# A change to a kernel

A Trainium2 kernel in Tile for eight cores. Each change is traced through the code before it is run; then its result is given, and at the end why.

## The inputs

From the reference program:

~~~python
D_MODEL = 1024
BATCH = 1
SEQ = 512
DEPTH = 2
CHUNK = 64
N_MIXERS = 2
FOX_HEADS = 16
FOX_HEAD_DIM = D_MODEL // FOX_HEADS
FOX_Q_BLOCK = 128
FOX_IN = 3 * D_MODEL + FOX_HEADS
GLA_HEADS = 4
GLA_KEY_DIM = D_MODEL // 2
GLA_VAL_DIM = D_MODEL
GLA_DK = GLA_KEY_DIM // GLA_HEADS
GLA_DV = GLA_VAL_DIM // GLA_HEADS
GLA_GATE_RANK = 16
GLA_GATE_TAU = 16.0
GLA_IN = 2 * GLA_KEY_DIM + GLA_VAL_DIM + GLA_GATE_RANK + GLA_VAL_DIM
D_FF = 4 * D_MODEL
EPS = 1e-6
N_FOX_LAYERS = (DEPTH + 1) // 2
N_GLA_LAYERS = DEPTH // 2
kernel_name = 'fox_gla_hybrid_trunk'
_drawn_inputs = setup_float32
def setup_float32(seed: int = 0) -> dict:
    key = jax.random.key(0)
    ks = jax.random.split(key, 14)
    D = D_MODEL
    nrm = jax.random.normal
    x = nrm(ks[0], (BATCH, SEQ, D), jnp.float32)
    fox_w_in = nrm(ks[1], (N_FOX_LAYERS, D, FOX_IN), jnp.float32) * D ** -0.5
    fox_b_f = jax.random.uniform(ks[2], (N_FOX_LAYERS, FOX_HEADS), jnp.float32, 0.0, 3.0)
    fox_w_out = nrm(ks[3], (N_FOX_LAYERS, D, D), jnp.float32) * D ** -0.5
    gla_w_in = nrm(ks[4], (N_GLA_LAYERS, D, GLA_IN), jnp.float32) * D ** -0.5
    gla_w_gate_up = nrm(ks[5], (N_GLA_LAYERS, GLA_GATE_RANK, GLA_KEY_DIM), jnp.float32) * GLA_GATE_RANK ** -0.5
    gla_b_gate = 0.1 * nrm(ks[6], (N_GLA_LAYERS, GLA_KEY_DIM), jnp.float32)
    gla_norm_g = 1.0 + 0.05 * nrm(ks[7], (N_GLA_LAYERS, GLA_DV), jnp.float32)
    gla_w_out = nrm(ks[8], (N_GLA_LAYERS, GLA_VAL_DIM, D), jnp.float32) * GLA_VAL_DIM ** -0.5
    mlp_w_up = nrm(ks[9], (DEPTH, D, D_FF), jnp.float32) * D ** -0.5
    mlp_w_down = nrm(ks[10], (DEPTH, D_FF, D), jnp.float32) * D_FF ** -0.5
    norm_mix_g = 1.0 + 0.05 * nrm(ks[11], (DEPTH, D), jnp.float32)
    norm_mlp_g = 1.0 + 0.05 * nrm(ks[12], (DEPTH, D), jnp.float32)
    norm_final_g = 1.0 + 0.05 * nrm(ks[13], (D,), jnp.float32)
    return {'x': x, 'fox_w_in': fox_w_in, 'fox_b_f': fox_b_f, 'fox_w_out': fox_w_out,
            'gla_w_in': gla_w_in, 'gla_w_gate_up': gla_w_gate_up, 'gla_b_gate': gla_b_gate,
            'gla_norm_g': gla_norm_g, 'gla_w_out': gla_w_out,
            'mlp_w_up': mlp_w_up, 'mlp_w_down': mlp_w_down,
            'norm_mix_g': norm_mix_g, 'norm_mlp_g': norm_mlp_g, 'norm_final_g': norm_final_g}
def setup_float32(seed=0):
    import zlib
    import numpy as np
    out = dict(_drawn_inputs(seed))
    spreads = {}
    factors = {'gla_b_gate': 2.983, 'gla_norm_g': 3.142}
    for name, (base, spread) in spreads.items():
        noise = np.random.default_rng([zlib.crc32(name.encode()), seed]).standard_normal(out[name].shape)
        drawn = base * np.exp(spread * noise) if base else spread * noise
        out[name] = __import__('jax').numpy.asarray(drawn.astype(out[name].dtype))
    for name, factor in factors.items():
        out[name] = (out[name] * factor).astype(out[name].dtype)
    return out
def setup_inputs():
    return {k: jnp.asarray(v).astype(jnp.bfloat16) for k, v in setup_float32(0).items()}
~~~

## The kernel

This version passes the check below. Parts that the changes do not touch are left out, as marked.

~~~python
import numpy as np
from concourse import mybir
import concourse.bass as bass
AF = mybir.ActivationFunctionType
OP = mybir.AluOpType
AX = mybir.AxisListType
BF = mybir.dt.bfloat16
F32 = mybir.dt.float32
U16 = mybir.dt.uint16
D = 1024
KT = 8
NCH = 4
T = 128
TC = 16
EPS = 1e-6
NEG = -1.0e30
ALL = ("core_a", "core_b", "hbm")
INF = 1e9
BIG = 5.0e34
def input_shard_spec():
    return {
        "fox_b_f": (None, ALL),
# ... lines 23 to 33 left out
    ident = (p == f).astype(np.float32)
# ... lines 35 to 46 left out
class _Op:
    def __init__(self, alts, out, ins, dma=None):
        self.alts, self.out, self.ins, self.dma = alts, out, ins, dma
def _n(ap):
    s = 1
    for v in list(ap.shape)[1:]:
        s *= int(v)
    return s
# ... lines 55 to 74 left out
    def __init__(self, name, eng, psum):
        self.name, self.eng, self.psum = name, eng, psum
# ... lines 77 to 85 left out
    def __init__(self, shape, dt, name, need):
        self.shape, self.dt, self.name, self.need = shape, dt, name, need
class _Wait:
    def __init__(self, flag):
        self.flag = flag
class _Stream:
    def __init__(self, gen, prio):
        self.gen, self.prio, self.item = gen, prio, None
class _Sched:
# ... lines 95 to 97 left out
        self.flags, self.live = set(), []
        self.dma = 0.0
        self.psum, self.names = psum, banknames
        self.banks = {i: 0.0 for i in range(8)}
        self.held = {}
        self.cur = None
    def key(self, ap):
        return ap.tensor.name
# ... lines 106 to 157 left out
    def free(self, *tiles):
        for t in tiles:
            k = t[:].tensor.name
            b = self.held.pop(k)
            self.banks[b] = max(self.used.get(k, {"x": 0.0}).values()) + 0.15
    def do(self, item):
        if isinstance(item, _Wait):
            return None
        if isinstance(item, _Bank):
            b = min(self.banks, key=lambda i: self.banks[i])
            del self.banks[b]
            t = self.psum.tile(item.shape, item.dt, name=item.name, tag=f"b{b}")
# ... lines 170 to 174 left out
        return None
    def spawn(self, gen, prio):
        s = _Stream(gen, prio)
        prev, self.cur = self.cur, s
        try:
            s.item = next(gen)
            self.live.append(s)
        except StopIteration:
            pass
        self.cur = prev
    def run(self):
        while self.live:
            es = [(self.est(s.item), s) for s in self.live]
            m = min(e for e, _ in es)
            assert m < INF, "streams wait for each other"
            s = min((q for q in es if q[0] <= m + 0.01), key=lambda q: q[1].prio)[1]
            self.cur = s
            r = self.do(s.item)
            try:
                s.item = s.gen.send(r)
            except StopIteration:
                self.live.remove(s)
def kernel(tc, ins, outs):
    nc = tc.nc
    ET = mybir.EngineType
    with tc.manual_schedule(engines={ET.PE, ET.Activation, ET.DVE, ET.Pool, ET.SP}):
        _body(tc, nc, ins, outs)
def _body(tc, nc, ins, outs):
    out = outs[0]
    x = ins["x"]
    pe, dve, act, sp, pool = nc.tensor, nc.vector, nc.scalar, nc.sync, nc.gpsimd
    banks = set()
    isps = lambda ap: ap.tensor.name in banks
    P_, V_, A_, G_ = (_Eng(n, e, isps) for n, e in (("pe", pe), ("dve", dve), ("act", act), ("pool", pool)))
    SYNC = mybir.DependencyInfo(mybir.DependencyClass.Sync, mybir.DependencyReason.DATA)
    def copy(o, i):
        op = A_.copy(o, i)
        op.alts += V_.tensor_copy(o, i).alts
        return op
    def copy3(o, i):
        op = copy(o, i)
        op.alts += G_.tensor_copy(o, i).alts
        return op
    def mul(o, i, s):
        op = A_.mul(o, i, s)
        op.alts += V_.tensor_scalar(o, i, s, None, OP.mult).alts
        return op
    class _Either:
        def __getattr__(self, meth):
            def call(*a, **k):
                op = getattr(V_, meth)(*a, **k)
                op.alts += getattr(G_, meth)(*a, **k).alts
                return op
            return call
    E_ = _Either()
    tab = _const_table()
    NTAB = tab.shape[1]
    tab_d = nc.inline_tensor(tab, name="ctab")
    NA = 146
    sb = tc.sbuf_pool(name="sb", bufs=1)
    ps = tc.psum_pool(name="ps", bufs=1)
    with sb as sb, ps as ps:
        sd = _Sched(ps, banks)
        def bank(shape, dt, name, *need):
            return _Bank(shape, dt, name, list(need))
        xs = sb.tile([T, D], BF, name="xs")
        sp.dma_start(out=xs[:], in_=x[0, 0:T, :])
        pid = sp.partition_id()
        act.preload_act_table_set("natural_log_exp_and_others")
        ctab = sb.tile([128, NTAB], U16, name="ctab_sb")
        act.dma_start(out=ctab[:, 0:NA], in_=tab_d[:, 0:NA])
        gl = sb.tile([16, 128], BF, name="gl")
        act.dma_start(out=gl[:], in_=ins["norm_mix_g"].rearrange("l (k p) -> (l k) p", p=128))
        wi = ins["fox_w_in"]
        wfq = [sb.tile([128, KT, 128], BF, name=f"wfq{j}") for j in range(3)]
        wfr = sb.tile([128, KT, 2], BF, name="wfr")
        xo = sb.tile([TC, NCH, D], BF, name="xo")
        def load_fox(j):
            sp.dma_start(out=wfq[j][:], in_=wi[0, :, bass.ds(pid * 128 + j * D, 128)].rearrange("(k p) c -> p k c", p=128))
        load_fox(2)
        sp.dma_start(out=xo[:], in_=x[0].rearrange("(c r t) d -> r t c d", c=NCH, t=TC)[bass.ds(pid, 1), :, :, :].squeeze(0))
        load_fox(0)
        load_fox(1)
        sp.dma_start(out=wfr[:], in_=wi[0, :, bass.ds(pid * 2 + 3 * D, 2)].rearrange("(k p) c -> p k c", p=128))
        bf2 = sb.tile([1, 2], BF, name="bf2")
        sp.dma_start(out=bf2[:], in_=ins["fox_b_f"][:, :])
        sp.dma_start(out=ctab[:, NA:], in_=tab_d[:, NA:])
        glb = sb.tile([25, 128], BF, name="glb")
        sp.dma_start(out=glb[0:16, :], in_=ins["norm_mlp_g"].rearrange("l (k p) -> (l k) p", p=128))
        sp.dma_start(out=glb[16:24, :], in_=ins["norm_final_g"].rearrange("(k p) -> k p", p=128))
        sp.dma_start(out=glb[24:25, :], in_=ins["gla_norm_g"][:, :])
        paced = []
        def load(dst, src, big=True, hold=None):
            n = 2 if len(paced) < 4 else 1
            prev = paced[-n] if big and len(paced) >= n else None
            size = _n(dst) * 2 * 128
            dur = size / 170e3 if _n(dst[:, 0:1]) == 128 else size / 330e3
            def fire():
                d = sp.dma_start(out=dst, in_=src)
                if hold is not None:
                    tc.add_manual_dep(d.ins, hold.res.ins.name, SYNC, reason="first exchanges go ahead of the weights")
                if prev is not None:
                    tc.add_manual_dep(d.ins, prev.res.ins.name, SYNC, reason="pace the weight loads")
                return d
            op = _Op([("sp", fire, 0.4)], dst, [prev.out] if prev else ([hold.out] if hold else []),
                     dma=(0.6, dur if big else 0.2, 1.2))
            if big:
                paced.append(op)
            return op
        wfo = sb.tile([128, D], BF, name="wfo")
        sp.dma_start(out=wfo[:], in_=ins["fox_w_out"][0, :, :])
        wup = [[sb.tile([128, 4, 512], BF, name=f"wup{l}{q}") for q in range(2)] for l in range(2)]
        wdn = [[sb.tile([128, 2, D], BF, name=f"wdn{l}{q}") for q in range(2)] for l in range(2)]
        def load_mlp(l, hold=None):
            u = ins["mlp_w_up"][l, :, :].rearrange("(k p) c -> p k c", p=128)
            d = ins["mlp_w_down"][l, :, :].rearrange("(k p) c -> p k c", p=128)
            for q in range(2):
                yield load(wup[l][q][:], u[:, q * 4:(q + 1) * 4, :], hold=hold)
            for q in range(2):
                yield load(wdn[l][q][:], d[:, q * 2:(q + 1) * 2, :])
            sd.flags.add(("wm", l))
        gi = ins["gla_w_in"]
        headi = pid // 2
        wg = [sb.tile([128, KT, 128], BF, name=f"wg{j}") for j in range(4)]
        wz = sb.tile([128, KT, 16], BF, name="wz")
        gu = sb.tile([16, 128], BF, name="gu")
        gub = sb.tile([1, 128], BF, name="gub")
        wgo = sb.tile([128, D], BF, name="wgo")
        def loads(hold):
            yield from load_mlp(0, hold)
            yield load(wz[:], gi[0, :, 2048:2064].rearrange("(k p) c -> p k c", p=128), False)
            yield load(gu[:], ins["gla_w_gate_up"][0, :, :], False)
            yield load(gub[:], ins["gla_b_gate"][:, :], False)
            sd.flags.add("wz")
            for j, off in [(1, headi * 128 + 512), (0, headi * 128), (3, pid * 128 + 1024), (2, pid * 128 + 2064)]:
                yield load(wg[j][:], gi[0, :, bass.ds(off, 128)].rearrange("(k p) c -> p k c", p=128))
            yield load(wgo[:], ins["gla_w_out"][0, :, :])
            sd.flags.add("wg")
            yield from load_mlp(1)
        F = lambda a: a.bitcast(F32)
        cb16 = lambda o, n: ctab[:, o:o + n].bitcast(BF)
        ident = cb16(0, 128)
        stack = cb16(128, 16)
        nm = sb.tile([128, 2], F32, name="nm")
# ... lines 319 to 321 left out
        pairm = cb16(NA + 256, 128)
        gmask = sb.tile([128, 128], U16, name="gmask")
        rst = sb.tile([128, 128], F32, name="rst")
        onesb = sb.tile([128, 128], BF, name="onesb")
        onesf = sb.tile([128, 128], F32, name="onesf")
        epst = sb.tile([128, 1], F32, name="epst")
        epsg = sb.tile([128, 1], F32, name="epsg")
        wfp = sb.tile([128, KT, 128], BF, name="wfp")
        bfr = sb.tile([1, 128], BF, name="bfr")
        qa = [[sb.tile([128, T], BF, name=f"qa{h}{c}") for c in range(NCH)] for h in range(2)]
        ka = [[sb.tile([128, T], BF, name=f"ka{h}{c}") for c in range(NCH)] for h in range(2)]
        vx = [sb.tile([128, 3, 64], BF, name=f"vx{c}") for c in range(NCH)]
        mz = [sb.tile([128, 128], BF, name=f"mz{c}") for c in range(NCH)]
        at = [sb.tile([128, 128], BF, name=f"at{c}") for c in range(NCH)]
        kz = [sb.tile([128, 2, 128], BF, name=f"kz{c}") for c in range(NCH)]
        fc = [sb.tile([128, T], F32, name=f"fc{c}") for c in range(NCH)]
        gT = sb.tile([128, 16], F32, name="gT")
        gT2 = sb.tile([128, 25], F32, name="gT2")
        fb = sb.tile([128, 2], F32, name="fb")
        gb = sb.tile([128, 1], F32, name="gb")
        wc = sb.tile([128, KT, 128], BF, name="wc")
        wzT = sb.tile([16, KT, 128], BF, name="wzT")
        S = sb.tile([128, 128], F32, name="S")
        sk2 = [sb.tile([128, TC], BF, name=f"sk2{c}") for c in range(NCH)]
        pool.memset(onesb[:], 1.0)
        pool.memset(epst[:], EPS)
        pool.memset(epsg[:], EPS * 128)
        pool.memset(bfr[:], 0.0)
        pool.memset(F(wfp[:]), 0.0)
        pool.memset(onesf[:], 1.0)
        hn0 = sb.tile([128, KT, T], BF, name="hn0")
        hres = [sb.tile([128, KT, TC], F32, name=f"h{c}") for c in range(NCH)]
        PW = 1026
        parts, recvs, mys, alls = {}, {}, {}, {}
        for b in range(4):
            for c in range(NCH):
                recvs[b, c] = recvs[0, c] if b == 3 else sb.tile([128, PW if b == 2 else D], BF, name=f"recv{b}{c}")
        for b in range(5):
            for c in range(0 if b else 1, NCH):
                mys[b, c] = sb.tile([128, KT, TC], BF, name=f"my{b}{c}")
                alls[b, c] = sb.tile([128, KT, 128] if b == 4 else [128, 8, KT, TC], BF, name=f"all{b}{c}")
        so = [t[:] for (b, c), t in recvs.items() if b < 3] + [t[:] for t in alls.values()]
        GCOL = {1: (gT2, 0), 2: (gT, 8), 3: (gT2, 8), 4: (gT2, 16)}
        for c in range(NCH):
            for h, (b, mb) in enumerate(((64, 96), (96, 64))):
                pool.memset(F(qa[h][c][64:128, :]), 0.0)
                pool.memset(F(ka[h][c][64:128, :]), 0.0)
                pool.memset(qa[h][c][b:b + 3, :], 1.0)
# ... lines 370 to 374 left out
        for c in range(NCH):
            pool.memset(F(at[c][:]), 0.0)
            pool.memset(F(kz[c][:]), 0.0)
        def tmp(c, name, shape, dt, tag=None):
            return sb.tile(shape, dt, name=f"{name}_{c}", tag=f"{tag or name}_{c}")
        with tc.collective(replica_groups=[list(range(8))], shared_outs=so, sems=36) as cc:
            sems = list(cc.sems)
            def xchg(dst, src, **kw):
                def fire():
                    s = sems.pop(0)
                    inc = cc.remote_dma_broadcast_einops(dst, src, remote_sem=s, **kw)
                    cc.wait_inc(s, inc, acquire=[dst])
                return _Op([("pool", fire, 0.1)], dst, [src], dma=(0.35, 0.73, 0.2))
            def setup():
                pw = yield bank([128, T], F32, "pw")
                while sd.clk["pe"] < 9.0:
                    yield P_.matmul(pw[:], onesb[:], onesb[:], start=True, stop=True)
                sd.free(pw)
            def gains():
# ... lines 394 to 407 left out
            def gains2():
                pgl = yield bank([128, 25], BF, "pgl2", glb[:])
                yield P_.transpose(pgl[:], glb[:], ident[0:25, 0:25])
                yield V_.tensor_copy(gT2[:], pgl[:])
                sd.free(pgl)
                yield V_.tensor_copy(gmask[:], cb16(NA + 384, 128))
            def own():
                N = NCH * TC
# ... lines 416 to 419 left out
                sq0 = sb.tile([128, KT, N], BF, name="sq0")
                yield A_.activation(sq0[:], px[:], AF.Square)
                hg0 = sb.tile([128, KT, N], F32, name="hg0")
# ... lines 423 to 425 left out
                rs0 = sb.tile([128, N], F32, name="rs0")
# ... lines 427 to 436 left out
                sd.spawn(loads(op), (-9, 0))
                sd.cur.prio = (6, 0)
                for c in range(NCH):
                    yield copy(hres[c][:], px[:, :, c * TC:(c + 1) * TC])
                sd.free(px)
            def gateconst():
                yield _Wait("wz")
                pt = yield bank([16, KT, 128], BF, "pwz", wz[:])
                yield [P_.transpose(pt[:, k, :], wz[:, k, :], ident) for k in range(KT)]
                yield copy(wzT[:], pt[:])
                sd.free(pt)
                for q in range(2):
                    pw = yield bank([128, 4, 128], F32, "pwc", wzT[:])
                    yield [P_.matmul(pw[:, k, :], wzT[:, q * 4 + k, :], gu[:], start=True, stop=True) for k in range(4)]
                    yield copy(wc[:, q * 4:(q + 1) * 4, :], pw[:])
                    sd.free(pw)
                pb = yield bank([128, 1], F32, "pgb", gub[:])
                yield P_.matmul(pb[:], gub[:], onesb[0:1, 0:1], start=True, stop=True)
                yield V_.tensor_copy(gb[:], pb[:])
                sd.free(pb)
                sd.flags.add("gconst")
            def pre():
                a = sb.tile([128, 1], F32, name="ssa")
                b = sb.tile([128, 1], F32, name="ssb")
                sq = tmp(0, "sqa", [128, 512], BF, "ls")
                sv = tmp(0, "sqb", [128, 512], BF, "gmn")
                yield A_.activation(sq[:], xs[:, 0:512], AF.Square, accum_out=a[:])
                yield V_.scalar_tensor_tensor(sv[:], xs[:, 512:1024], 1.0, xs[:, 512:1024], OP.mult, OP.mult, accum_out=b[:])
                yield V_.tensor_tensor(a[:], a[:], b[:], OP.add)
                yield A_.activation(a[:], a[:], AF.Ln, bias=epst[:], scale=1.0 / D)
                yield A_.activation(a[:], a[:], AF.Exp, scale=-0.5)
                px = yield bank([128, KT, T], BF, "px", a[:])
                g4 = lambda k0, k1: V_.tensor_tensor(hn0[:, k0:k1, :], px[:, k0:k1, :],
                                                     gT[:, k0:k1].unsqueeze(2).to_broadcast([128, k1 - k0, T]), OP.mult)
                for q in range(2):
                    qs = slice(q * 512, (q + 1) * 512)
                    yield V_.tensor_scalar(xs[:, qs], xs[:, qs], a[:], None, OP.mult)
                    yield [P_.transpose(px[:, k, :], xs[:, k * 128:(k + 1) * 128], ident) for k in range(q * 4, q * 4 + 4)]
                for k in range(3):
                    yield A_.mul(hn0[:, k, :], px[:, k, :], gT[:, k:k + 1])
                yield g4(3, 8)
                sd.free(px)
                sd.flags.add(("hn", 0))
            def boundary(b, c, stage):
                p0 = sd.cur.prio
                sd.cur.prio = (-1, c)
                w = PW if b == 2 else D
                rv = recvs[b, c]
                yield xchg(rv[:], parts[b, c][:, 0:w], rearrange="R (S t) e -> S (R t) e")
                sk = stack
                if b == 2:
                    pq = yield bank([128, 1], F32, f"pq{c}", rv[:])
                    yield [P_.matmul(pq[:], pairm, rv[:, D + j:D + j + 1], start=(j == 0), stop=(j == 1)) for j in range(2)]
                    l1 = tmp(c, "l1", [128, 1], F32)
                    yield A_.activation(l1[:], pq[:], AF.Ln, bias=epsg[:], scale=1.0 / 256)
                    sd.free(pq)
                    yield A_.activation(l1[:], l1[:], AF.Exp, scale=-0.5)
                    sk = tmp(c, "sk", [128, TC], BF)
                    yield V_.tensor_scalar(sk[:], stack, l1[:], None, OP.mult)
                    sk = sk[:]
                elif b != 0:
                    sk = sk2[c][:]
                pr = yield bank([128, KT, TC], F32, f"pr{b}{c}", rv[:], sk)
                yield [P_.matmul(pr[:, k, :], rv[:, k * 128:(k + 1) * 128], sk, start=True, stop=True) for k in range(KT)]
                h = hres[c]
                yield V_.tensor_tensor(h[:], pr[:], h[:], OP.add)
                sd.free(pr)
                gt, g0 = GCOL[b + 1]
                gain = gt[:, g0:g0 + 8].unsqueeze(2).to_broadcast([128, KT, TC])
                my = mys[b + 1, c]
                if b in (0, 2):
                    yield V_.tensor_tensor(my[:], h[:], gain, OP.mult)
                    sd.spawn(rownorm(c), (stage, c))
                else:
                    sq = tmp(c, "sq", [128, KT, TC], BF)
                    yield V_.tensor_tensor(sq[:], h[:], h[:], OP.mult)
                    hg = tmp(c, "hg", [128, KT, TC], F32)
                    yield E_.tensor_tensor(hg[:], h[:], gain, OP.mult)
                    pss = yield bank([128, TC], F32, f"pss{b}{c}", sq[:])
                    yield [P_.matmul(pss[:], onesb[:], sq[:, k, :], start=(k == 0), stop=(k == KT - 1)) for k in range(KT)]
                    rs = tmp(c, "rs", [128, TC], F32)
                    yield A_.activation(rs[:], pss[:], AF.Ln, bias=epst[:], scale=1.0 / D)
                    sd.free(pss)
                    yield A_.activation(rs[:], rs[:], AF.Exp, scale=-0.5)
                    yield V_.tensor_tensor(my[:], hg[:], rs[:].unsqueeze(1).to_broadcast([128, KT, TC]), OP.mult)
                if b == 3:
                    pf = yield bank([128, 128], BF, f"pf{c}", my[:])
                    yield P_.transpose(pf[:], my[:].rearrange("p k t -> p (k t)"), ident)
                    ft = tmp(c, "ft", [128, 128], BF)
                    yield copy(ft[:], pf[:])
                    sd.free(pf)
                    yield xchg(alls[4, c][:], ft[:].rearrange_multi_partition("(k t) d -> k t d", k=8), repeat="R k t d -> S (R t) k d")
                else:
                    yield xchg(alls[b + 1, c][:], my[:], repeat="R p k t -> S p R k t")
                sd.cur.prio = (stage, c)
            def rownorm(c):
                sq = tmp(c, "sq", [128, KT, TC], BF)
                yield E_.tensor_tensor(sq[:], hres[c][:], hres[c][:], OP.mult)
                pss = yield bank([128, TC], F32, f"prn{c}", sq[:])
                yield [P_.matmul(pss[:], onesb[:], sq[:, k, :], start=(k == 0), stop=(k == KT - 1)) for k in range(KT)]
                rs = tmp(c, "rs", [128, TC], F32)
                yield A_.activation(rs[:], pss[:], AF.Ln, bias=epst[:], scale=1.0 / D)
                sd.free(pss)
                yield A_.activation(rs[:], rs[:], AF.Exp, scale=-1.0)
                yield E_.tensor_tensor(sk2[c][:], rs[:], stack, OP.mult)
            def new_part(b, c):
                if (b, c) not in parts:
                    parts[b, c] = sb.tile([128, PW], BF, name=f"part{b}{c}", tag=f"part{c}")
                return parts[b, c]
            def out_proj(b, c, lhs, w):
                pt = new_part(b, c)
                n = len(lhs)
                for hf in range(2):
                    po = yield bank([128, 512], F32, f"po{b}{c}{hf}", lhs[-1])
                    for f in range(n):
                        yield P_.matmul(po[:], lhs[f], w(f, hf), start=(f == 0), stop=(f == n - 1))
                    sd.spawn(evac(b, c, hf, po), sd.cur.prio)
                yield _Wait(("ev", b, c, 0))
                yield _Wait(("ev", b, c, 1))
            def evac(b, c, hf, po):
                yield copy(parts[b, c][:, hf * 512:(hf + 1) * 512], po[:])
                sd.free(po)
                sd.flags.add(("ev", b, c, hf))
            R = slice(64, 99)
            def fchain(c, pf):
                a = tmp(c, "fa", [128, T], F32, "rr")
                mn = tmp(c, "fmn", [128, T], F32, "bb")
                yield A_.activation(a[R, :], pf[R, :], AF.Abs, bias=fb[R, 0:1])
                yield A_.activation(mn[R, :], pf[R, :], AF.Relu, bias=fb[R, 1:2], scale=-1.0)
                sd.free(pf)
                yield A_.activation(a[R, :], a[R, :], AF.Exp, scale=-1.0)
                yield A_.activation(a[R, :], a[R, :], AF.Ln, bias=1.0)
                yield E_.tensor_tensor(a[R, :], a[R, :], mn[R, :], OP.add)
                if c:
                    yield _Wait(("c", c - 1))
                cn = fc[c]
                yield V_.tensor_tensor_scan(cn[R, :], onesf[R, :], a[R, :],
                                            0.0 if c == 0 else fc[c - 1][R, T - 1:T], OP.mult, OP.add)
                sd.flags.add(("c", c))
                hi = tmp(c, "fhi", [128, T], BF, "km")
                yield copy3(hi[R, :], cn[R, :])
                t1 = tmp(c, "ft1", [128, T], F32, "bc")
                yield V_.scalar_tensor_tensor(t1[R, :], hi[R, :], nm1[R, :], cn[R, :], OP.mult, OP.add)
                mid = tmp(c, "fmid", [128, T], BF, "qm")
                yield copy3(mid[R, :], t1[R, :])
                for h, b in ((0, 64), (1, 96)):
                    r = slice(b, b + 3)
                    yield V_.scalar_tensor_tensor(ka[h][c][r, :], mid[r, :], nm2[r, :], t1[r, :], OP.mult, OP.add)
                sd.flags.add(("f", c))
# ... lines 586 to 603 left out
            def fox(c):
                hn = alls[0, c] if c else hn0
                rhs = (lambda k: hn[:, :, k, :]) if c else (lambda k: hn[:, k, :])
                pr = sd.cur.prio
                yield _Wait(("hn", c))
                for j in (2, 0, 1):
                    pj = yield bank([128, T], F32, f"pj{c}{j}", hn[:], wfq[j][:])
                    yield [P_.matmul(pj[:], wfq[j][:, k, :], rhs(k), start=(k == 0), stop=(k == KT - 1))
                           for k in range(KT)]
                    sd.spawn(qkv(c, j, pj), pr)
                    if j == 2:
                        yield _Wait("fconst")
                        pf = yield bank([128, T], F32, f"pff{c}", hn[:], wfp[:])
                        yield [P_.matmul(pf[:], wfp[:, k, :], rhs(k), start=(k == 0), stop=(k == KT - 1))
                               for k in range(KT)]
                        sd.spawn(fchain(c, pf), (-1, c))
                for j in range(3):
                    yield _Wait(("qkv", c, j))
                yield _Wait(("f", c))
                if c:
                    yield _Wait(("kv", c - 1))
# ... lines 625 to 650 left out
                yield from out_proj(0, c, [oT[:]], lambda f, hf: wfo[:, hf * 512:(hf + 1) * 512])
            def qkv(c, j, pj):
                if j == 2:
                    vT = tmp(c, "vT", [128, T], BF)
                    yield copy(vT[:], pj[:])
                    sd.free(pj)
                    pv = yield bank([128, T], BF, f"pv{c}", vT[:])
                    yield P_.transpose(pv[:], vT[:], ident)
                    yield copy(vx[c][:, 0:3:2, :], pv[:].rearrange("p (h d) -> p h d", h=2))
                    sd.free(pv)
                else:
                    for h in range(2):
                        src = pj[h * 64:(h + 1) * 64, :]
                        yield (mul(qa[h][c][0:64, :], src, 0.125) if j == 0 else copy(ka[h][c][0:64, :], src))
                    sd.free(pj)
                sd.flags.add(("qkv", c, j))
# ... lines 667 to 694 left out
            GT = {}
            def gate(c, pg):
                ls = tmp(c, "ls", [128, 2, T], F32)
                mn = tmp(c, "gmn", [128, 2, T], F32)
                yield A_.activation(ls[:, 0, :], pg[:, 0, :], AF.Abs, bias=gb[:])
                yield V_.tensor_scalar(mn[:, 0, :], pg[:, 0, :], gb[:], 0.0, OP.add, OP.min)
                yield A_.activation(ls[:, 0, :], ls[:, 0, :], AF.Exp, scale=-1.0)
                yield A_.activation(ls[:, 0, :], ls[:, 0, :], AF.Ln, bias=1.0)
                yield E_.tensor_tensor(ls[:, 0, :], mn[:, 0, :], ls[:, 0, :], OP.subtract)
                bb = tmp(c, "bb", [128, 2, 64], F32)
                yield V_.tensor_tensor_scan(bb[:].rearrange("p a b -> p (a b)"), rst[:], ls[:, 0, :], 0.0, OP.mult, OP.add)
                bc = tmp(c, "bc", [128, 2, 64], F32)
                yield V_.tensor_tensor(bc[:], bb[:], bb[:, :, 31:32].to_broadcast([128, 2, 64]), OP.subtract)
                eq = tmp(c, "eq", [128, T], F32)
                ek = tmp(c, "ek", [128, T], F32)
                yield A_.activation(ek[:], bc[:].rearrange("p a b -> p (a b)"), AF.Exp, scale=-1.0 / 16)
                yield A_.activation(eq[:], bc[:].rearrange("p a b -> p (a b)"), AF.Exp, scale=1.0 / 16)
                ee = tmp(c, "ee", [128, 2, 2], F32)
                yield A_.activation(ee[:], bb[:, :, 31:64:32], AF.Exp, scale=1.0 / 16)
                GT[c] = (eq, ek, ee)
                sd.flags.add(("gate", c))
            def silu(c, pg):
                ls = tmp(c, "lr", [128, T], F32)
                sr = tmp(c, "mr2", [128, T], F32, "sr")
# ... lines 719 to 737 left out
            def gla(c):
                hn = alls[2, c]
                pr = sd.cur.prio
                def proj(name, w, bt=None):
                    pj = yield bank([128, 2, T] if bt else [128, T], F32, f"{name}{c}", hn[:], w[:])
                    yield [P_.matmul(pj[:, 0, :] if bt else pj[:], w[:, k, :], hn[:, :, k, :],
                                     start=(k == 0), stop=(k == KT - 1)) for k in range(KT)]
                    return pj
                yield _Wait("wg")
                yield _Wait("gconst")
                pg = yield from proj("pgg", wc, True)
                sd.spawn(gate_free(c, pg), (-1, c))
                pk0 = yield from proj("pgk", wg[1])
                pq0 = yield from proj("pgq", wg[0])
                pv0 = yield from proj("pgv0", wg[3])
                sd.spawn(gv(c, pv0), pr)
# ... lines 754 to 803 left out
                yield _Wait(("ss", c))
            def gate_free(c, pg):
                g = gate(c, pg)
                n = 0
                for it in g:
                    yield it
                    n += 1
                    if n == 2:
                        sd.free(pg)
# ... lines 813 to 818 left out
            def sumsq(c, po):
                o2 = tmp(c, "o2", [128, T], BF)
                yield A_.activation(o2[:], po[:], AF.Square)
                sd.free(po)
                pt = new_part(2, c)
                pss = yield bank([128, 1], F32, f"pgss{c}", o2[:])
                yield P_.matmul(pss[:], o2[:], onesb[:, 0:1], start=True, stop=True)
                yield V_.tensor_copy(pt[:, D:D + 1], pss[:])
                yield V_.scalar_tensor_tensor(pt[:, D + 1:D + 2], pss[:], 1.0, pt[:, D:D + 1], OP.mult, OP.subtract)
                sd.free(pss)
                sd.flags.add(("ss", c))
            def chunk(c):
                yield from fox(c)
                yield from boundary(0, c, 1)
                yield from mlp(0, c)
                yield from boundary(1, c, 2)
                yield from gla(c)
                yield from boundary(2, c, 3)
                yield from mlp(1, c)
                yield from boundary(3, c, 4)
                a = alls[4, c]
                o = out[0, c * T:(c + 1) * T, :]
                yield _Op([("sp", lambda: sp.dma_start(out=o, in_=a[:].rearrange("p k d -> p (k d)")), 0.4)],
                          o, [a[:]])
            for t, v in ((xs, 2.6), (wfq[2], 5.2), (xo, 5.6), (wfq[0], 7.0), (wfq[1], 8.4), (wfr, 8.9), (gl, 3.5),
                         (ctab, 2.9), (bf2, 9.0), (onesb, 0.3), (glb, 10.0), (wfo, 10.0)):
                sd.ready[t[:].tensor.name] = v
            sd.dma = 8.9
            sd.clk["pool"] = 3.0
            sd.spawn(gains(), (-3, 0))
            sd.spawn(pre(), (-3, 1))
            sd.spawn(own(), (-2, 0))
            sd.ready[mys[0, 1][:].tensor.name] = 0.0
            for c in range(NCH):
                sd.spawn(chunk(c), (0, c))
            sd.spawn(gains2(), (6, 0))
            sd.spawn(gateconst(), (6, 1))
            sd.spawn(setup(), (9, 0))
            sd.run()
~~~

## The check

Each version is built for the chip and then run in the instruction-level simulator with its race detector on. The run must end, and the outputs must be finite and agree with the reference within bounds. A version can fail by a data race, a semaphore race, a deadlock, NaN or inf, wrong values, a read of memory that it has not written, or a refusal by the build. The simulator fills memory that was never written with NaN and refuses most reads of bytes that still belong to an earlier tile. Tile gives a tile its slot at its first write; tiles of one tag take their slots in the order in which the code first writes them, while other ready work may be reordered; a deadlock over slots is found when the kernel is built. The race detector takes semaphore waits and drains, with what follows from them, as order. Queue order serves between TensorE's matmuls and transposes, except in the row-tile case below; on another engine it does not order a compute instruction's write after an earlier compute instruction's read, whatever the distance. It also counts as data races, when nothing orders them, two engines on one PSUM bank and 32-partition quadrant, reads included; two matmuls from different row tiles of one tiling mode into one bank and quadrant; and two Pool instructions in which different Q7 cores both read or both write the same 16 partitions, the cores being counted from each operand's start partition. A wait on an engine's compute instruction covers its earlier compute instructions. Most reads of SBUF or PSUM bytes last written under another tensor's name are refused, padding included.

## Change 1, to the kernel above

~~~diff
--- before.py
+++ after.py
@@ -254,10 +254,10 @@
         load_fox(2)
         sp.dma_start(out=xo[:], in_=x[0].rearrange("(c r t) d -> r t c d", c=NCH, t=TC)[bass.ds(pid, 1), :, :, :].squeeze(0))
         load_fox(0)
+        sp.dma_start(out=wfr[:], in_=wi[0, :, bass.ds(pid * 2 + 3 * D, 2)].rearrange("(k p) c -> p k c", p=128))
         load_fox(1)
-        sp.dma_start(out=wfr[:], in_=wi[0, :, bass.ds(pid * 2 + 3 * D, 2)].rearrange("(k p) c -> p k c", p=128))
         bf2 = sb.tile([1, 2], BF, name="bf2")
-        sp.dma_start(out=bf2[:], in_=ins["fox_b_f"][:, :])
+        act.dma_start(out=bf2[:], in_=ins["fox_b_f"][:, :])
         sp.dma_start(out=ctab[:, NA:], in_=tab_d[:, NA:])
         glb = sb.tile([25, 128], BF, name="glb")
         sp.dma_start(out=glb[0:16, :], in_=ins["norm_mlp_g"].rearrange("l (k p) -> (l k) p", p=128))
@@ -296,15 +296,14 @@
         gi = ins["gla_w_in"]
         headi = pid // 2
         wg = [sb.tile([128, KT, 128], BF, name=f"wg{j}") for j in range(4)]
-        wz = sb.tile([128, KT, 16], BF, name="wz")
-        gu = sb.tile([16, 128], BF, name="gu")
-        gub = sb.tile([1, 128], BF, name="gub")
+        wz = sb.tile([128, KT, 128], BF, name="wz")
+        gu = sb.tile([128, 128], BF, name="gu")
         wgo = sb.tile([128, D], BF, name="wgo")
         def loads(hold):
             yield from load_mlp(0, hold)
-            yield load(wz[:], gi[0, :, 2048:2064].rearrange("(k p) c -> p k c", p=128), False)
-            yield load(gu[:], ins["gla_w_gate_up"][0, :, :], False)
-            yield load(gub[:], ins["gla_b_gate"][:, :], False)
+            yield load(wz[:, :, 0:16], gi[0, :, 2048:2064].rearrange("(k p) c -> p k c", p=128), False)
+            yield load(gu[0:16, :], ins["gla_w_gate_up"][0, :, :], False)
+            yield load(gu[32:33, :], ins["gla_b_gate"][:, :], False)
             sd.flags.add("wz")
             for j, off in [(1, headi * 128 + 512), (0, headi * 128), (3, pid * 128 + 1024), (2, pid * 128 + 2064)]:
                 yield load(wg[j][:], gi[0, :, bass.ds(off, 128)].rearrange("(k p) c -> p k c", p=128))
@@ -338,13 +337,12 @@
         gT = sb.tile([128, 16], F32, name="gT")
         gT2 = sb.tile([128, 25], F32, name="gT2")
         fb = sb.tile([128, 2], F32, name="fb")
-        gb = sb.tile([128, 1], F32, name="gb")
-        wc = sb.tile([128, KT, 128], BF, name="wc")
-        wzT = sb.tile([16, KT, 128], BF, name="wzT")
         S = sb.tile([128, 128], F32, name="S")
         sk2 = [sb.tile([128, TC], BF, name=f"sk2{c}") for c in range(NCH)]
         pool.memset(onesb[:], 1.0)
         pool.memset(epst[:], EPS)
+        pool.memset(F(wz[:]), 0.0)
+        pool.memset(F(gu[:]), 0.0)
         pool.memset(epsg[:], EPS * 128)
         pool.memset(bfr[:], 0.0)
         pool.memset(F(wfp[:]), 0.0)
@@ -353,14 +351,22 @@
         hres = [sb.tile([128, KT, TC], F32, name=f"h{c}") for c in range(NCH)]
         PW = 1026
         parts, recvs, mys, alls = {}, {}, {}, {}
+        def pieces(b, c):
+            end = PW if b == 2 else D
+            return [(0, 512), (512, end)] if b and c == NCH - 1 else [(0, end)]
         for b in range(4):
             for c in range(NCH):
-                recvs[b, c] = recvs[0, c] if b == 3 else sb.tile([128, PW if b == 2 else D], BF, name=f"recv{b}{c}")
+                recvs[b, c] = [sb.tile([128, e - a], BF, name=f"recv{b}{c}{a}", tag=f"recv{b if b in (1, 2) else 0}{c}{a}")
+                               if b < 3 or c == NCH - 1 else recvs[0, c][0] for a, e in pieces(b, c)]
         for b in range(5):
             for c in range(0 if b else 1, NCH):
-                mys[b, c] = sb.tile([128, KT, TC], BF, name=f"my{b}{c}")
-                alls[b, c] = sb.tile([128, KT, 128] if b == 4 else [128, 8, KT, TC], BF, name=f"all{b}{c}")
-        so = [t[:] for (b, c), t in recvs.items() if b < 3] + [t[:] for t in alls.values()]
+                n = KT + 1 if b == 2 else KT
+                mys[b, c] = sb.tile([128, n, TC], BF, name=f"my{b}{c}")
+                alls[b, c] = sb.tile([128, KT, 128] if b == 4 else [128, 8, n, TC], BF, name=f"all{b}{c}")
+                if b == 2:
+                    pool.memset(mys[b, c][:, KT, :], 0.0)
+                    pool.memset(mys[b, c][32:33, KT, :], 1.0)
+        so = [t[:] for (b, c), ts in recvs.items() for t in ts if b < 3 or c == NCH - 1] + [t[:] for t in alls.values()]
         GCOL = {1: (gT2, 0), 2: (gT, 8), 3: (gT2, 8), 4: (gT2, 16)}
         for c in range(NCH):
             for h, (b, mb) in enumerate(((64, 96), (96, 64))):
@@ -377,14 +383,15 @@
             pool.memset(F(kz[c][:]), 0.0)
         def tmp(c, name, shape, dt, tag=None):
             return sb.tile(shape, dt, name=f"{name}_{c}", tag=f"{tag or name}_{c}")
-        with tc.collective(replica_groups=[list(range(8))], shared_outs=so, sems=36) as cc:
+        with tc.collective(replica_groups=[list(range(8))], shared_outs=so, sems=40) as cc:
             sems = list(cc.sems)
             def xchg(dst, src, **kw):
+                ex = 0.73 * _n(dst) / 1024
                 def fire():
                     s = sems.pop(0)
                     inc = cc.remote_dma_broadcast_einops(dst, src, remote_sem=s, **kw)
                     cc.wait_inc(s, inc, acquire=[dst])
-                return _Op([("pool", fire, 0.1)], dst, [src], dma=(0.35, 0.73, 0.2))
+                return _Op([("pool", fire, 0.1)], dst, [src], dma=(0.35, ex, 0.2))
             def setup():
                 pw = yield bank([128, T], F32, "pw")
                 while sd.clk["pe"] < 9.0:
@@ -439,22 +446,11 @@
                 for c in range(NCH):
                     yield copy(hres[c][:], px[:, :, c * TC:(c + 1) * TC])
                 sd.free(px)
-            def gateconst():
-                yield _Wait("wz")
-                pt = yield bank([16, KT, 128], BF, "pwz", wz[:])
-                yield [P_.transpose(pt[:, k, :], wz[:, k, :], ident) for k in range(KT)]
-                yield copy(wzT[:], pt[:])
-                sd.free(pt)
-                for q in range(2):
-                    pw = yield bank([128, 4, 128], F32, "pwc", wzT[:])
-                    yield [P_.matmul(pw[:, k, :], wzT[:, q * 4 + k, :], gu[:], start=True, stop=True) for k in range(4)]
-                    yield copy(wc[:, q * 4:(q + 1) * 4, :], pw[:])
-                    sd.free(pw)
-                pb = yield bank([128, 1], F32, "pgb", gub[:])
-                yield P_.matmul(pb[:], gub[:], onesb[0:1, 0:1], start=True, stop=True)
-                yield V_.tensor_copy(gb[:], pb[:])
-                sd.free(pb)
-                sd.flags.add("gconst")
+            def evac0(px0, n):
+                for k in range(n):
+                    yield A_.mul(hn0[:, k, :], px0[:, k, :], gT[:, k:k + 1])
+                sd.free(px0)
+                sd.flags.add("hn0a")
             def pre():
                 a = sb.tile([128, 1], F32, name="ssa")
                 b = sb.tile([128, 1], F32, name="ssb")
@@ -465,28 +461,35 @@
                 yield V_.tensor_tensor(a[:], a[:], b[:], OP.add)
                 yield A_.activation(a[:], a[:], AF.Ln, bias=epst[:], scale=1.0 / D)
                 yield A_.activation(a[:], a[:], AF.Exp, scale=-0.5)
-                px = yield bank([128, KT, T], BF, "px", a[:])
-                g4 = lambda k0, k1: V_.tensor_tensor(hn0[:, k0:k1, :], px[:, k0:k1, :],
-                                                     gT[:, k0:k1].unsqueeze(2).to_broadcast([128, k1 - k0, T]), OP.mult)
-                for q in range(2):
-                    qs = slice(q * 512, (q + 1) * 512)
+                KA = 3
+                px0 = yield bank([128, KA, T], BF, "px0", a[:])
+                px1 = yield bank([128, KT - KA, T], BF, "px1", a[:])
+                for k0, k1, px in ((0, KA, px0), (KA, KT, px1)):
+                    qs = slice(k0 * 128, k1 * 128)
                     yield V_.tensor_scalar(xs[:, qs], xs[:, qs], a[:], None, OP.mult)
-                    yield [P_.transpose(px[:, k, :], xs[:, k * 128:(k + 1) * 128], ident) for k in range(q * 4, q * 4 + 4)]
-                for k in range(3):
-                    yield A_.mul(hn0[:, k, :], px[:, k, :], gT[:, k:k + 1])
-                yield g4(3, 8)
-                sd.free(px)
+                    yield [P_.transpose(px[:, k - k0, :], xs[:, k * 128:(k + 1) * 128], ident) for k in range(k0, k1)]
+                sd.spawn(evac0(px0, KA), (-3, 1))
+                yield V_.tensor_tensor(hn0[:, KA:KT, :], px1[:], gT[:, KA:KT].unsqueeze(2).to_broadcast([128, KT - KA, T]), OP.mult)
+                sd.free(px1)
+                yield _Wait("hn0a")
                 sd.flags.add(("hn", 0))
             def boundary(b, c, stage):
                 p0 = sd.cur.prio
                 sd.cur.prio = (-1, c)
-                w = PW if b == 2 else D
-                rv = recvs[b, c]
-                yield xchg(rv[:], parts[b, c][:, 0:w], rearrange="R (S t) e -> S (R t) e")
+                ps_ = pieces(b, c)
+                rvs = recvs[b, c]
+                if len(ps_) == 1:
+                    yield xchg(rvs[0][:], parts[b, c][0], rearrange="R (S t) e -> S (R t) e")
+                else:
+                    yield _Wait(("sent", b, c))
+                rv = lambda k: rvs[k * 128 // 512 if len(ps_) > 1 else 0][:, k * 128 % (512 if len(ps_) > 1 else D):][:, 0:128]
+                last = rvs[-1]
+                n0 = ps_[-1][0]
                 sk = stack
                 if b == 2:
-                    pq = yield bank([128, 1], F32, f"pq{c}", rv[:])
-                    yield [P_.matmul(pq[:], pairm, rv[:, D + j:D + j + 1], start=(j == 0), stop=(j == 1)) for j in range(2)]
+                    pq = yield bank([128, 1], F32, f"pq{c}", last[:])
+                    yield [P_.matmul(pq[:], pairm, last[:, D - n0 + j:D - n0 + j + 1], start=(j == 0), stop=(j == 1))
+                           for j in range(2)]
                     l1 = tmp(c, "l1", [128, 1], F32)
                     yield A_.activation(l1[:], pq[:], AF.Ln, bias=epsg[:], scale=1.0 / 256)
                     sd.free(pq)
@@ -496,16 +499,17 @@
                     sk = sk[:]
                 elif b != 0:
                     sk = sk2[c][:]
-                pr = yield bank([128, KT, TC], F32, f"pr{b}{c}", rv[:], sk)
-                yield [P_.matmul(pr[:, k, :], rv[:, k * 128:(k + 1) * 128], sk, start=True, stop=True) for k in range(KT)]
+                pr = yield bank([128, KT, TC], F32, f"pr{b}{c}", rvs[0][:], sk)
+                for q in range(2):
+                    yield [P_.matmul(pr[:, k, :], rv(k), sk, start=True, stop=True) for k in range(q * 4, q * 4 + 4)]
                 h = hres[c]
                 yield V_.tensor_tensor(h[:], pr[:], h[:], OP.add)
                 sd.free(pr)
                 gt, g0 = GCOL[b + 1]
                 gain = gt[:, g0:g0 + 8].unsqueeze(2).to_broadcast([128, KT, TC])
-                my = mys[b + 1, c]
+                my = mys[b + 1, c][:, 0:KT, :]
                 if b in (0, 2):
-                    yield V_.tensor_tensor(my[:], h[:], gain, OP.mult)
+                    yield V_.tensor_tensor(my, h[:], gain, OP.mult)
                     sd.spawn(rownorm(c), (stage, c))
                 else:
                     sq = tmp(c, "sq", [128, KT, TC], BF)
@@ -518,16 +522,22 @@
                     yield A_.activation(rs[:], pss[:], AF.Ln, bias=epst[:], scale=1.0 / D)
                     sd.free(pss)
                     yield A_.activation(rs[:], rs[:], AF.Exp, scale=-0.5)
-                    yield V_.tensor_tensor(my[:], hg[:], rs[:].unsqueeze(1).to_broadcast([128, KT, TC]), OP.mult)
+                    yield V_.tensor_tensor(my, hg[:], rs[:].unsqueeze(1).to_broadcast([128, KT, TC]), OP.mult)
                 if b == 3:
-                    pf = yield bank([128, 128], BF, f"pf{c}", my[:])
-                    yield P_.transpose(pf[:], my[:].rearrange("p k t -> p (k t)"), ident)
+                    pf = yield bank([128, 128], BF, f"pf{c}", my)
+                    yield P_.transpose(pf[:], my.rearrange("p k t -> p (k t)"), ident)
                     ft = tmp(c, "ft", [128, 128], BF)
                     yield copy(ft[:], pf[:])
                     sd.free(pf)
                     yield xchg(alls[4, c][:], ft[:].rearrange_multi_partition("(k t) d -> k t d", k=8), repeat="R k t d -> S (R t) k d")
                 else:
-                    yield xchg(alls[b + 1, c][:], my[:], repeat="R p k t -> S p R k t")
+                    if b == 1:
+                        yield _Wait("wz")
+                        pz = yield bank([128, TC], F32, f"pz{c}", my, wz[:])
+                        yield [P_.matmul(pz[:], wz[:, k, :], my[:, k, :], start=(k == 0), stop=(k == KT - 1)) for k in range(KT)]
+                        yield copy(mys[2, c][0:16, KT, :], pz[0:16, :])
+                        sd.free(pz)
+                    yield xchg(alls[b + 1, c][:], mys[b + 1, c][:], repeat="R p k t -> S p R k t")
                 sd.cur.prio = (stage, c)
             def rownorm(c):
                 sq = tmp(c, "sq", [128, KT, TC], BF)
@@ -541,21 +551,36 @@
                 yield E_.tensor_tensor(sk2[c][:], rs[:], stack, OP.mult)
             def new_part(b, c):
                 if (b, c) not in parts:
-                    parts[b, c] = sb.tile([128, PW], BF, name=f"part{b}{c}", tag=f"part{c}")
+                    ps_ = pieces(b, c)
+                    tg = "s" if len(ps_) > 1 else ""
+                    parts[b, c] = [sb.tile([128, 514 if tg else PW], BF, name=f"part{b}{c}{a}", tag=f"part{c}{a}{tg}")[:, 0:e - a]
+                                   for a, e in ps_]
                 return parts[b, c]
             def out_proj(b, c, lhs, w):
-                pt = new_part(b, c)
+                new_part(b, c)
                 n = len(lhs)
                 for hf in range(2):
                     po = yield bank([128, 512], F32, f"po{b}{c}{hf}", lhs[-1])
                     for f in range(n):
                         yield P_.matmul(po[:], lhs[f], w(f, hf), start=(f == 0), stop=(f == n - 1))
-                    sd.spawn(evac(b, c, hf, po), sd.cur.prio)
+                    sd.spawn(evac(b, c, hf, po), (-1, c))
                 yield _Wait(("ev", b, c, 0))
                 yield _Wait(("ev", b, c, 1))
             def evac(b, c, hf, po):
-                yield copy(parts[b, c][:, hf * 512:(hf + 1) * 512], po[:])
+                pt = parts[b, c]
+                if len(pt) == 1:
+                    yield copy(pt[0][:, hf * 512:(hf + 1) * 512], po[:])
+                else:
+                    for q in range(2):
+                        yield copy(pt[hf][:, q * 256:(q + 1) * 256], po[:, q * 256:(q + 1) * 256])
                 sd.free(po)
+                if len(pt) > 1:
+                    if hf and b == 2:
+                        yield _Wait(("ss", c))
+                    if hf:
+                        yield _Wait(("sent0", b, c))
+                    yield xchg(recvs[b, c][hf][:], pt[hf], rearrange="R (S t) e -> S (R t) e")
+                    sd.flags.add(("sent" if hf else "sent0", b, c))
                 sd.flags.add(("ev", b, c, hf))
             R = slice(64, 99)
             def fchain(c, pf):
@@ -606,17 +631,16 @@
                 rhs = (lambda k: hn[:, :, k, :]) if c else (lambda k: hn[:, k, :])
                 pr = sd.cur.prio
                 yield _Wait(("hn", c))
-                for j in (2, 0, 1):
-                    pj = yield bank([128, T], F32, f"pj{c}{j}", hn[:], wfq[j][:])
-                    yield [P_.matmul(pj[:], wfq[j][:, k, :], rhs(k), start=(k == 0), stop=(k == KT - 1))
-                           for k in range(KT)]
-                    sd.spawn(qkv(c, j, pj), pr)
-                    if j == 2:
+                for j in (2, 0, 3, 1):
+                    if j == 3:
                         yield _Wait("fconst")
-                        pf = yield bank([128, T], F32, f"pff{c}", hn[:], wfp[:])
-                        yield [P_.matmul(pf[:], wfp[:, k, :], rhs(k), start=(k == 0), stop=(k == KT - 1))
-                               for k in range(KT)]
-                        sd.spawn(fchain(c, pf), (-1, c))
+                    w = wfp if j == 3 else wfq[j]
+                    pj = yield bank([128, T], F32, f"pj{c}{j}", hn[:], w[:])
+                    yield [P_.matmul(pj[:], w[:, k, :], rhs(k), start=(k == 0), stop=(k == KT - 1)) for k in range(KT)]
+                    if j == 3:
+                        sd.spawn(fchain(c, pj), (-1, c))
+                    else:
+                        sd.spawn(qkv(c, j, pj), pr)
                 for j in range(3):
                     yield _Wait(("qkv", c, j))
                 yield _Wait(("f", c))
@@ -696,8 +720,8 @@
             def gate(c, pg):
                 ls = tmp(c, "ls", [128, 2, T], F32)
                 mn = tmp(c, "gmn", [128, 2, T], F32)
-                yield A_.activation(ls[:, 0, :], pg[:, 0, :], AF.Abs, bias=gb[:])
-                yield V_.tensor_scalar(mn[:, 0, :], pg[:, 0, :], gb[:], 0.0, OP.add, OP.min)
+                yield A_.activation(ls[:, 0, :], pg[:], AF.Abs)
+                yield V_.tensor_scalar(mn[:, 0, :], pg[:], 0.0, None, OP.min)
                 yield A_.activation(ls[:, 0, :], ls[:, 0, :], AF.Exp, scale=-1.0)
                 yield A_.activation(ls[:, 0, :], ls[:, 0, :], AF.Ln, bias=1.0)
                 yield E_.tensor_tensor(ls[:, 0, :], mn[:, 0, :], ls[:, 0, :], OP.subtract)
@@ -744,8 +768,8 @@
                                      start=(k == 0), stop=(k == KT - 1)) for k in range(KT)]
                     return pj
                 yield _Wait("wg")
-                yield _Wait("gconst")
-                pg = yield from proj("pgg", wc, True)
+                pg = yield bank([128, T], F32, f"pgg{c}", hn[:], gu[:])
+                yield P_.matmul(pg[:], gu[:], hn[:, :, KT, :], start=True, stop=True)
                 sd.spawn(gate_free(c, pg), (-1, c))
                 pk0 = yield from proj("pgk", wg[1])
                 pq0 = yield from proj("pgq", wg[0])
@@ -820,11 +844,12 @@
                 o2 = tmp(c, "o2", [128, T], BF)
                 yield A_.activation(o2[:], po[:], AF.Square)
                 sd.free(po)
-                pt = new_part(2, c)
+                pt = new_part(2, c)[-1]
+                d0 = D - pieces(2, c)[-1][0]
                 pss = yield bank([128, 1], F32, f"pgss{c}", o2[:])
                 yield P_.matmul(pss[:], o2[:], onesb[:, 0:1], start=True, stop=True)
-                yield V_.tensor_copy(pt[:, D:D + 1], pss[:])
-                yield V_.scalar_tensor_tensor(pt[:, D + 1:D + 2], pss[:], 1.0, pt[:, D:D + 1], OP.mult, OP.subtract)
+                yield V_.tensor_copy(pt[:, d0:d0 + 1], pss[:])
+                yield V_.scalar_tensor_tensor(pt[:, d0 + 1:d0 + 2], pss[:], 1.0, pt[:, d0:d0 + 1], OP.mult, OP.subtract)
                 sd.free(pss)
                 sd.flags.add(("ss", c))
             def chunk(c):
@@ -840,8 +865,8 @@
                 o = out[0, c * T:(c + 1) * T, :]
                 yield _Op([("sp", lambda: sp.dma_start(out=o, in_=a[:].rearrange("p k d -> p (k d)")), 0.4)],
                           o, [a[:]])
-            for t, v in ((xs, 2.6), (wfq[2], 5.2), (xo, 5.6), (wfq[0], 7.0), (wfq[1], 8.4), (wfr, 8.9), (gl, 3.5),
-                         (ctab, 2.9), (bf2, 9.0), (onesb, 0.3), (glb, 10.0), (wfo, 10.0)):
+            for t, v in ((xs, 2.6), (wfq[2], 5.2), (xo, 5.6), (wfq[0], 7.0), (wfq[1], 8.9), (wfr, 7.4), (gl, 3.5),
+                         (ctab, 2.9), (bf2, 4.5), (onesb, 0.3), (glb, 10.0), (wfo, 10.0)):
                 sd.ready[t[:].tensor.name] = v
             sd.dma = 8.9
             sd.clk["pool"] = 3.0
@@ -852,6 +877,5 @@
             for c in range(NCH):
                 sd.spawn(chunk(c), (0, c))
             sd.spawn(gains2(), (6, 0))
-            sd.spawn(gateconst(), (6, 1))
             sd.spawn(setup(), (9, 0))
             sd.run()
~~~

### Trace

1. Hunks in order.
   - DMA order: `wfr` moves ahead of `wfq1`; `bf2` moves to the ACT queue.
   - `wz` grows to [128,8,128] and `gu` to [128,128]. `gub`, `gb`, `wc` and `wzT` go. Pool memsets are added for `wz` and `gu`.
   - `pieces` splits recv and part into two for chunk 3 at b=1..3, with new tags. `mys[2,c]` and `alls[2,c]` get a ninth row. `so` is rebuilt.
   - Semaphores go from 36 to 40; `xchg` gets a new time estimate.
   - `gateconst` goes; `evac0` is added; `pre` uses two banks, `px0` and `px1`.
   - `boundary` reads lists, splits its matmuls and adds `pz`.
   - `new_part`, `out_proj` and `evac` handle pieces and send early.
   - `fox` runs j as 2,0,3,1. `gate` has no bias operand. `gla` makes `pg` with one matmul. `sumsq` uses `d0`. The `ready` numbers change.

2. DMA order. `bf2` is created before `act.dma_start(out=bf2[:], ...)`, and `wfr` is created above. Only the issuing queue of `bf2` and the place of `wfr` in the order change. Tile generates the waits of the readers, so no order rested on the SP queue.

3. Does every byte of `wz` and `gu` have a writer? `pool.memset(F(wz[:]), 0.0)` covers 128 columns for each k, then the load writes `wz[:, :, 0:16]`. For `gu` the memset covers all rows, then the loads write rows 0..15 and row 32. The memsets are traced before `sd.run()` issues the loads, so Tile records write after write under one name. The matmul `wz[:, k, :]` has K=128, M=128 and N=16 into `pz` [128,16] fp32: legal.

4. Row KT of `mys[2,c]`. The memset zeroes [:,8,:], the next one writes 1.0 to [32:33,8,:], and later `copy(mys[2, c][0:16, KT, :], pz[0:16, :])` writes rows 0..15. The two Pool memsets involve different Q7 cores on partitions 32..47, counted from each operand's start. The Trainium skill's GPSIMD page says consecutive Pool instructions are no barrier between cores. These two overlap in one tile, so Tile records the write-after-write edge and supplies the wait. The copy starts at partition 0 and runs on ACT or DVE, both of which can read PSUM.

5. Gate arithmetic. `gu[:]` as stationary against `hn[:, :, KT, :]` ([128,8,16], 128 columns) gives the sum over rows 0..15 of gate_up times z, plus row 32 times 1.0, which is the bias. The other rows are zero times zero. `my` is already normalised at b=1, so z equals the old x·Wz, with one bf16 rounding moved. `pg` is [128,T], and `gate` reads `pg[:]` twice. `gate_free` frees after the item with n==2, following both reads. The values agree to rounding.

6. Flags of the removed block. `gconst` was waited for in the printed `gla`, and that wait is gone. `wz` is now awaited in `boundary` at b=1 and is set by `loads` as before. By then `pr` and `pss` are freed, so the stream holds no bank. Part of `gla` is left out; any other use there is not guessed at.

7. `pre`. `px0` is 3·128·2 = 768 bytes and `px1` is 1280 bytes, each within a 2 KiB bank. The column slices are 0:384 and 384:1024. Transposes k=0..2 write px0 indices 0..2, and k=3..7 write px1 indices 0..4. ACT reads px0 and DVE reads px1, in different banks. `hn0` is complete before ("hn",0), because `hn0a` follows the third `A_.mul`.

8. Indices in `boundary`. For c=0, `rv(4)` is piece 0 at 512 % 1024 = 512. For c=3, b=1: k=0 is piece 0 at 0, k=3 piece 0 at 384, k=4 piece 1 at 0, k=7 piece 1 at 384. At b=2 the sums sit at `D - n0 + j`: 1024 and 1025 for c=0, 512 and 513 in a 514-wide piece for c=3. `sumsq` writes at `d0` = 1024 or 512. These agree, and the second piece is sent only after `("ss", c)`, so those columns are written before the send.

9. Can the streams block? In `evac` with hf=1, b=2, c=3, the order is free(po), wait ss, wait sent0, send, then set sent and ev. `out_proj` waits for ev, and `boundary` then waits for sent. This needs `sumsq` to be spawned before `out_proj` finishes; that spawn lies in the left-out part of `gla`, so it stays open. `sent0` depends only on the first copies and send. No bank is held at any of these waits.

10. Do the two halves of `po` meet in one bank? `copy(pt[hf][:, ...], po[...])` may give one half to ACT and the other to DVE. The PSUM page counts reads against reads as a collision. Both accesses belong to one tensor, so Tile's bank tracking serialises them.

11. Semaphores. The old count is 3 for `alls[0,1..3]` plus 4·4·2 = 32, which is 35 of 36. Three splits add 3, giving 38; 40 suffices. Each send pops its own semaphore.

12. Part tags. Chunk 3 uses part30 at b=0 and part30s/part3512s at b=1..3, one slot each. part23 needs part13 released, which depends only on the send. The b=2 values need the b=1 exchange to have returned, so no cycle appears.

13. Receive tags. For (0,3) the tag is recv030 at 1024 wide; for (3,3) it is recv030 at 512 wide plus recv03512. So two tiles share one slot, and both are in `so`. Would opening the collective need both at once? If `shared_outs` counted as a write, recv33 would wait there for the release of recv03, whose readers come later: a slot cycle. The printed lines show the first explicit write of recv33 in its `xchg`, after recv03's matmuls, and do not show `shared_outs` writing. The Trainium skill does not say. A peer sends b=3 only after this core's b=2 gather, itself after its recv03 reads, so the bytes are free across cores. The point remains open.

14. `fox`. The `wfp` matmuls now come third, after `fconst`, into bank `pj{c}3`, which `fchain` frees. The waits still cover qkv 0..2 and f.

15. Space. `wz` +1792 bytes, nine-row `alls` +1024, recv03512 +1024, parts about +2.1 KiB; `wc` and `wzT` give back 4096. Growth is small and the total cannot be formed.

16. Weighing. No printed line yields a wrong index, an unwritten byte or an unordered pair. The riskiest access is the send into `recv33`, sharing a slot with `recv03`; the lines that close it are its first write in `evac` and the dependency chain through the b=2 gather. The remaining danger is a slot deadlock at build time if `shared_outs` claims both tiles. The version is expected to pass, with that reservation.

Verdict before the run: it passes the check (chance of passing: 57 in 100).

### Result

The version deadlocked.

~~~text
concourse.bass_interp.DeadlockException: Deadlock detected!
Tile recv330_225 (needed by I-324, InstRemoteDMABroadcastHostgenTriggerAnt from kernel.py::386) is waiting for a slot of tag 'recv030' of pool 'sb' (bufs=1); all of that tag's slots are held by recv030_214.
If the tiles on a line above must be live at the same time, raise bufs= for their tag or give some of them another tag.
Core 0, ins I-325, InstRegisterAlu from kernel.py::386 deadlocked waiting for instruction I-324, InstRemoteDMABroadcastHostgenTriggerAnt from kernel.py::386 to start in instruction I-325
Core 0, ins I-509, InstRemoteDMABroadcastHostgenTriggerAnt from kernel.py::392 deadlocked waiting for instruction I-324, InstRemoteDMABroadcastHostgenTriggerAnt from kernel.py::386 to complete in instruction I-509
Core 0, ins I-509, InstRemoteDMABroadcastHostgenTriggerAnt from kernel.py::392 deadlocked waiting for instruction I-325, InstRegisterAlu from kernel.py::386 to start in instruction I-509
Core 0, ins I-510, InstRemoteWaitInc from kernel.py::393 deadlocked waiting for instruction I-324, InstRemoteDMABroadcastHostgenTriggerAnt from kernel.py::386 to complete in instruction I-510
Core 0, ins I-510, InstRemoteWaitInc from kernel.py::393 deadlocked waiting for instruction I-509, InstRemoteDMABroadcastHostgenTriggerAnt from kernel.py::392 to complete in instruction I-510
Core 0, ins I-513, InstRemoteDMABroadcastHostgenTriggerAnt from kernel.py::392 deadlocked waiting for instruction I-510, InstRemoteWaitInc from kernel.py::393 to start in instruction I-513
Core 0, ins I-514, InstRemoteWaitInc from kernel.py::393 deadlocked waiting for instruction I-324, InstRemoteDMABroadcastHostgenTriggerAnt from kernel.py::386 to complete in instruction I-514
Core 0, ins I-514, InstRemoteWaitInc from kernel.py::393 deadlocked waiting for ins
~~~

## Trying a fix

Step 13 names this slot cycle: the send I-324 needs recv330_225, while recv030_214 holds the only slot of tag recv030. Both tiles are in `shared_outs=so`. Splitting chunk 3 at b=0 too lets b=3 reuse the b=0 tiles themselves, as chunks 0..2 do.

~~~diff
--- before.py
+++ after.py
@@ -354,9 +354,9 @@
         def pieces(b, c):
             end = PW if b == 2 else D
-            return [(0, 512), (512, end)] if b and c == NCH - 1 else [(0, end)]
+            return [(0, 512), (512, end)] if c == NCH - 1 else [(0, end)]
         for b in range(4):
             for c in range(NCH):
-                recvs[b, c] = [sb.tile([128, e - a], BF, name=f"recv{b}{c}{a}", tag=f"recv{b if b in (1, 2) else 0}{c}{a}")
-                               if b < 3 or c == NCH - 1 else recvs[0, c][0] for a, e in pieces(b, c)]
+                recvs[b, c] = recvs[0, c] if b == 3 else [sb.tile([128, e - a], BF, name=f"recv{b}{c}{a}", tag=f"recv{b}{c}{a}")
+                                                          for a, e in pieces(b, c)]
         for b in range(5):
             for c in range(0 if b else 1, NCH):
@@ -367,5 +367,5 @@
                     pool.memset(mys[b, c][:, KT, :], 0.0)
                     pool.memset(mys[b, c][32:33, KT, :], 1.0)
-        so = [t[:] for (b, c), ts in recvs.items() for t in ts if b < 3 or c == NCH - 1] + [t[:] for t in alls.values()]
+        so = [t[:] for (b, c), ts in recvs.items() for t in ts if b < 3] + [t[:] for t in alls.values()]
         GCOL = {1: (gT2, 0), 2: (gT, 8), 3: (gT2, 8), 4: (gT2, 16)}
         for c in range(NCH):
~~~

Every receive tile now has its own tag and appears once in `so`, so none waits for another's slot there. The extra split raises the sends from 38 to 39, within 40. One 1024-byte receive tile and the 2052-byte `part30` slot go, so space shrinks. Chunk 3 at b=0 now takes the split path of `evac`. A fault in that path, or in the widened gate rows, could still show, since the deadlock stopped the run early. Chance of passing: 77 in 100.

The patched version passed the check.

The pass confirms that with no two tiles of `so` on one slot the opening can start, and that 39 sends fit 40 semaphores. It was one run and was not run on a chip. I-324, called a send above, is not one of the exchanges: it comes from line 386, `with tc.collective(...)`, while the exchanges come from line 392 in `fire`. The patch cures the fault. It keeps the b=1..3 splits and gives up the undivided b=0 exchange of chunk 3, adding one send. Another place to mend is the tag expression alone: `tag=f"recv{b}{c}{a}"` would leave `pieces` as it was, at the price of 1024 bytes more per partition than in change 1.

## Why change 1 failed

The deciding rule is that opening the collective needs every buffer of `shared_outs` in its slot at once. It is read from the message, which places the wait at the opening, together with `so`. The slot held by the b=0 tile can come free only after the matmuls in `boundary(0, 3, 1)`, and these follow sends that wait for the opening, so no schedule escapes.

Before the change `recvs[0, c] if b == 3` reused one tile, and the filter `b < 3` listed it once.

On a chip. The build stops while the instructions are being ordered, so no program exists and nothing reaches a chip.

The trace in hindsight. Step 13 reached the place, the shared tag and the cycle, then left it: "The printed lines show the first explicit write of recv33 in its `xchg`". It took the first explicit write as the moment a slot is needed, and step 16 listed that write among the lines that close the access, keeping the slot deadlock only as a reservation. Nothing had shown that an operand in `shared_outs` is exempt from needing a slot.

The printed code pointed the other way. Before the change every tile in `so` had a slot of its own. The list passed to the opening names buffers that peers will write, which is a reason to expect all of them to be placed there. The argument about free bytes across cores concerned a later moment and could not settle this.

The counts of step 11 hold, 35 semaphores before and 38 after, if the sends into `alls[0, 1..3]`, which lie in left-out lines, are three. Step 9's open point about `sumsq` did not arise: the patched version keeps that wait at b=2 and passed.

To carry over. When tiles listed in a collective's `shared_outs` share a `tag`, check that the tag has a slot for each of them (with `bufs=1`, that no two share it), since the opening needs them all before any later reader can release one.
